# A change to a kernel

A Trainium2 kernel in raw Bass. Each change is traced through the code before it is run; then its result is given, and at the end why.

## The inputs

From the reference program:

~~~python
D_MODEL = 1024
BATCH = 1
SEQ = 1024
DEPTH = 2
N_MEM = 256
EPS = 1e-6
CHUNK = 64
CONV_W = 4
GLA_HEADS = 4
GLA_DK = 64
GLA_DV = 128
GLA_KEY = GLA_HEADS * GLA_DK
GLA_VAL = GLA_HEADS * GLA_DV
GLA_GATE_RANK = 16
GLA_GATE_NORM = 16.0
LRU_WIDTH = D_MODEL // 2
LRU_BLOCKS = 4
LRU_BLOCK = LRU_WIDTH // LRU_BLOCKS
LRU_C = 8.0
AB_IN = 2 * GLA_KEY + 2 * GLA_VAL + GLA_GATE_RANK + 2 * LRU_WIDTH
AB_MIX = GLA_VAL + LRU_WIDTH
GDN_HEADS = 8
GDN_DK = 128
GDN_DV = 128
GDN_KEY = GDN_HEADS * GDN_DK
GDN_VAL = GDN_HEADS * GDN_DV
GDN_CONV_CH = 2 * GDN_KEY + GDN_VAL
GDN_IN = GDN_CONV_CH + GDN_VAL + 2 * GDN_HEADS
XA_HEADS = 4
XA_DH = D_MODEL // XA_HEADS
D_FF = 4 * D_MODEL
N_EVEN = (DEPTH + 1) // 2
N_ODD = DEPTH // 2
kernel_name = "hybrid_gla_rglru_gdn_memxattn_block"
F32 = jnp.float32
~~~

The reference program's inputs, by name, type and shape:

~~~text
x: float32 [1, 1024, 1024]
mem: float32 [1, 256, 1024]
mix_pre_g: float32 [2, 1024]
mix_post_g: float32 [2, 1024]
ab_w_in: float32 [1, 1024, 2576]
gla_gk_w2: float32 [1, 16, 256]
gla_gk_b: float32 [1, 256]
gla_norm_g: float32 [1, 128]
lru_conv_w: float32 [1, 4, 512]
lru_conv_b: float32 [1, 512]
lru_w_a: float32 [1, 4, 128, 128]
lru_b_a: float32 [1, 512]
lru_w_x: float32 [1, 4, 128, 128]
lru_b_x: float32 [1, 512]
lru_lambda: float32 [1, 512]
ab_w_out: float32 [1, 1024, 1024]
gdn_w_in: float32 [1, 1024, 4112]
gdn_conv_w: float32 [1, 4, 3072]
gdn_a_log: float32 [1, 8]
gdn_dt_bias: float32 [1, 8]
gdn_norm_g: float32 [1, 128]
gdn_w_out: float32 [1, 1024, 1024]
xa_pre_g: float32 [2, 1024]
xa_mem_g: float32 [2, 1024]
xa_post_g: float32 [2, 1024]
xa_w_q: float32 [2, 1024, 1024]
xa_w_kv: float32 [2, 1024, 2048]
xa_w_o: float32 [2, 1024, 1024]
mlp_pre_g: float32 [2, 1024]
mlp_post_g: float32 [2, 1024]
mlp_w1: float32 [2, 1024, 4096]
mlp_w2: float32 [2, 4096, 1024]
~~~

## The kernel

This version passes the check below. Parts that the changes do not touch are left out, as marked.

~~~python
from contextlib import ExitStack
import concourse.bass as bass
from concourse import mybir
F32 = mybir.dt.float32
F32R = mybir.dt.float32r
U8 = mybir.dt.uint8
ALU = mybir.AluOpType
ACT = mybir.ActivationFunctionType
AX_X = mybir.AxisListType.X
ds = bass.ds
P = 128
D = 1024
# ... lines 13 to 18 left out
LEVELS = 7
# ... lines 20 to 34 left out
class Steps:
    AHEAD = 2
    def __init__(self, sem, names):
        self.sem, self.names, self.next = sem, names.split(), 0
    def credit(self, eng):
        self.eng = eng
        eng.sem_inc(self.sem, self.AHEAD * len(self.names))
    def at(self, name, i=0):
        return (i + self.AHEAD) * len(self.names) + (self.names.index(name) + 1)
    def done(self, ins, name, i=None):
        assert self.names[self.next] == name, (self.names[self.next], name)
        self.next = (self.next + 1) % len(self.names)
        ins.then_inc(self.sem, 1)
        if i is not None:
            self.eng.wait_ge(self.sem, self.at(name, i))
class Chain:
    def __init__(self, eng, sem):
        self.eng, self.sem, self.base, self.k = eng, sem, 0, 0
# ... lines 53 to 66 left out
        self.slot, self.prev, self.nth, self.after, self.lag = [], [], [], [], []
        self.at, self.by_hand = {}, set()
# ... lines 69 to 95 left out
        plan.at[name] = (len(plan.slot), len(plan.banks))
# ... lines 97 to 133 left out
def build(nc, xT, memT, wstream, lru_w, gk_w2, pvec_in, consts_in, masks_in, outT):
# ... lines 135 to 137 left out
    with ExitStack() as ctx:
        def place(name, offset, shape, dt):
            return nc.alloc_sbuf_tensor_at(name, shape, dt, offset=base + offset)
        def sem(name):
            return ctx.enter_context(nc.semaphore(name))
# ... lines 143 to 152 left out
        masks = place("masks", 124416, [P, 2 * LEVELS + 2, P], U8)
# ... lines 154 to 160 left out
        ps = ctx.enter_context(nc.psum_tensor("ps", [P, 8, HALF], F32))
# ... lines 162 to 164 left out
        DIAG, COMPACT, CAUSAL = LEVELS, LEVELS + 1, 2 * LEVELS + 1
# ... lines 166 to 177 left out
        def bank(b, n=1):
            return flat(ps[:, b:b + n, :])
        def out_of(u):
            return bank(plan.banks[u][0], len(plan.banks[u]))
        E = [slice(e * HALF, (e + 1) * HALF) for e in range(2)]
        def uh(t, e):
            return unit(t)[:, E[e]]
        def hh(t, e):
            return hres[:, t, E[e]]
        def ph(t, hl, e):
            return act[:, t, hl, E[e]]
        def col(name, k=0):
            return pvec[:, ds(k + COL[name], 1)]
        def over(ap, n):
            return ap.unsqueeze(2).to_broadcast([P, ap.shape[1], n])
        def every(ap, n):
            return ap.unsqueeze(1).to_broadcast([P, n, ap.shape[1]])
        SQ, SSQ, RSTD = 16, 18, 19
        w_in = [sem(f"w_in{s}") for s in range(4)]
        w_hi = sem("w_hi")
        w_split = sem("w_split")
        unit_done = sem("unit_done")
        evac = sem("evac")
        const_in, mask_in, x_in, m_in, lruw_in = (sem(f"{k}_in") for k in ("const", "mask", "x", "m", "lruw"))
        x_tile_in = [sem(f"x_tile{t}_in") for t in range(KT)]
        cols_set = sem("cols_set")
        act_chain, dve_chain = sem("act_chain"), sem("dve_chain")
        act_waits, dve_waits, pe_waits = sem("act_waits"), sem("dve_waits"), sem("pe_waits")
        first_sq, first_used = sem("first_sq"), sem("first_used")
        sq_done, sq_used = sem("sq_done"), sem("sq_used")
        stat_done, rstd_ready = sem("stat_done"), sem("rstd_ready")
        normed_done = sem("normed_done")
        hi_ready, act_ready = sem("hi_ready"), sem("act_ready")
        h_new = sem("h_new")
        mem_sq, mem_ssq, mem_stat, mem_rstd = sem("mem_sq"), sem("mem_ssq"), sem("mem_stat"), sem("mem_rstd")
        mem_n, mem_hi, mem_ready = sem("mem_n"), sem("mem_hi"), sem("mem_ready")
        vt_done, v_ready = sem("vt_done"), sem("v_ready")
        xa_s, xa_t, xa_v, xa_max, xa_exp, xa_norm, xa_pt, xa_o = (
            sem(f"xa_{k}") for k in ("scores", "transposed", "weighted", "max", "exp", "norm", "pt", "out"))
        hid_hi, hid_ready = sem("hid_hi"), sem("hid_ready")
        gate_ready = sem("gate_ready")
        lru_conv, lru_lam, lru_in = sem("lru_conv"), sem("lru_lam"), sem("lru_in")
        lam_exp, lru_decay, lru_gain, lru_root, lru_y = (sem("lam_exp"), sem("lru_decay"), sem("lru_gain"),
                                                         sem("lru_root"), sem("lru_y"))
        gk_log, gk_part, gk_cum = sem("gk_log"), sem("gk_part"), sem("gk_cum")
        gprep = Steps(sem("gla_prep"), "sub")
        gpool = Steps(sem("gla_pool"), "E")
        gsel = Steps(sem("gla_select"), "m0 L0 m1 L1 m2 L2 m3 L3 S")
        gexp = Steps(sem("gla_exp"), "exp stage")
        gev = Steps(sem("gla_evac"), "tr o")
        gpe = Steps(sem("gla_pe"), "tr L0 L1 L2 L3 o s")
        o_sq, o_stat, o_ln, o_rstd, o_n = (sem(f"o_{k}") for k in ("sq", "stat", "ln", "rstd", "n"))
        conv_done, silu_done = sem("conv_done"), sem("silu_done")
        z_used = sem("z_used")
        stored = [sem("stored0"), sem("stored1")]
        loaded = [[sem(f"loaded_{k}{g}") for k in "qkvz"] for g in range(2)]
        ba_t, ba_copy, ba_sig, ba_x, ba_exp, ba_g, ba_cum, ba_done = (
            sem("ba_t"), sem("ba_copy"), sem("ba_sig"), sem("ba_x"), sem("ba_exp"), sem("ba_g"), sem("ba_cum"),
# ... lines 236 to 242 stand in the diff
        pact = [Steps(sem(f"gdn_prep_act{g}"), "kc eg E rk gt sq " + " ".join(f"q{n} t{n}" for n in inv) + " zd")
                for g in range(2)]
# ... lines 245 to 251 stand in the diff
        HEADS = [(0, 0), (1, 0), (0, 1), (1, 1), (2, 0), (3, 0), (2, 1), (3, 1)]
        READY = {"mix0": 0, "out0": KT, "xq0": 2 * KT, "xo0": 4 * KT, "mlp0": 5 * KT, "mix1": 7 * KT, "xq1": 9 * KT,
                 "xo1": 11 * KT, "mlp1": 12 * KT}
        POST_A, POST_B, PRE_A, PRE_B = 2, 3, 4, 5
        def norm_no(b, which):
            return 4 * b + which
        def added(b, which):
            first = {POST_A: 7 if b in (2, 5) else 10, POST_B: 14, PRE_A: 21, PRE_B: 28}
            return 28 * b + first[which]
        def in_lin(first, *shape):
            n = 1
            for k in shape:
                n *= k
            names = "abc"[:len(shape)]
            return lin[:, first:first + n].rearrange(f"p ({' '.join(names)}) -> p {' '.join(names)}",
                                                     **dict(zip(names, shape)))
        W2, W4 = 2 * CH, 4 * CH
        gla = {
            "E": [in_lin(j * 9 * W2, 9, 2, CH) for j in range(2)],
            "QZ": [in_lin(18 * W2 + j * W4, 4, CH) for j in range(2)],
            "AT": in_lin(18 * W2 + 2 * W4, 4, CH),
            "ktok": in_lin(18 * W2 + 3 * W4, 2, CH),
            "vtok": in_lin(19 * W2 + 3 * W4, 4, CH),
            "S": in_lin(19 * W2 + 4 * W4, 2, P),
            "VS": [in_lin(20 * W2 + (4 + j) * W4, 4, CH) for j in range(2)],
            "KS": [unit(18)[:, j * W2:(j + 1) * W2].rearrange("p (h n) -> p h n", h=2) for j in range(2)],
            "QS": [unit(18)[:, (2 + j) * W2:(3 + j) * W2].rearrange("p (h n) -> p h n", h=2) for j in range(2)],
            "decay": [small[:, 308 + 2 * j:310 + 2 * j].unsqueeze(2) for j in range(2)],
        }
        gs = [{name: small[:, 192 + 48 * g + 4 * k:196 + 48 * g + 4 * k] for k, name in
               enumerate(("rk", "sq", "g", "bt", "brk", "egt", "nb", "nbeg", "egs", "oss", "ro", "eq"))} for g in range(2)]
        def halves(ap, level):
            half = CH >> (level + 1)
            v = ap.rearrange("p h (n s t) -> p h n s t", s=2, t=half)
            return v[:, :, :, 0, :], v[:, :, :, 1, :]
        T64 = [(slice(64 * t, 64 * t + 64), slice(64 * t, 64 * t + 64)) for t in range(2)]
        Xc = unit(12)[:, 0:HALF].rearrange("p (m n) -> p m n", m=GDN_H // 2)
        Zc = unit(12)[:, HALF:SEQ].rearrange("p (h n) -> p h n", h=GDN_H)
        own = sq[:, 256:320]
        Qc = [sq[:, P * g:P * g + P].rearrange("p (t m n) -> p t m n", t=2, m=2) for g in range(2)]
        Qt = [sq[:, P * g:P * g + P].rearrange("p (m n) -> p m n", m=2) for g in range(2)]
        H = [range(4 * g, 4 * g + 4) for g in range(2)]
        def hd(t, g):
            return heads(t)[:, 4 * g:4 * g + 4, :]
        def un(t, g):
            return unit(t)[:, E[g]]
        def gb(g, k):
            return bank(4 * g + k)
        def last_column(t, g):
            return hd(t, g)[:, :, CH - 1:CH].rearrange("p h o -> p (h o)")
        def upper(ap, lv):
            half = CH >> (lv + 1)
            return ap.rearrange("p h (n s t) -> p h n s t", s=2, t=half)[:, :, :, 1, :]
        def gdn_slots(link, slot, per):
            slot(None, None, None, (0, 0))
# ... lines 307 to 357 left out
        def _(pool):
            def gla_prepare(c, j):
# ... lines 360 to 362 left out
                for level in range(LEVELS):
                    b_lo, b_up = halves(b, level)
                    e_lo, e_up = halves(e[:, level], level)
# ... lines 366 to 373 left out
                for level in range(LEVELS):
                    e_lo, e_up = halves(e[:, level], level)
                    tt(e_lo, e_lo, halves(k, level)[0], ALU.mult)
                    tt(e_up, e_up, halves(q, level)[1], ALU.mult)
# ... lines 378 to 402 left out
        def _(eng):
# ... lines 404 to 473 left out
            def rest(b, gain, k0, first=2, last=KT):
# ... lines 475 to 522 left out
            def attention(layer):
# ... lines 524 to 542 left out
                rest(b, "xa_pre_g", KT * layer)
# ... lines 544 to 584 left out
            def mlp(layer):
# ... lines 586 to 588 left out
                rest(b, "mlp_pre_g", KT * layer, 2, 4)
                for k in range(4):
                    hidden(u, k, h0)
                rest(b, "mlp_pre_g", KT * layer, 4)
# ... lines 593 to 627 left out
                else:
                    boundary(b, "mix_pre_g", KT, plan.at["mix1"][1], total, lambda: None)
                    rest(b, "mix_pre_g", KT)
# ... lines 631 to 683 left out
                    eng.wait_ge(gsel.sem, gsel.at("S", c - 2))
# ... lines 685 to 704 left out
                eng.wait_ge(gsel.sem, gsel.at("S", NCH - 1))
# ... lines 706 to 721 left out
            def mixer1():
# ... lines 723 to 776 left out
                def loads(g, p):
                    eng.wait_ge(pdve[g].sem, pdve[g].at("at", p - 1))
# ... lines 779 to 782 left out
                def key_squares(g, p):
                    eng.wait_ge(pdve[g].sem, pdve[g].at("sc", p - 1))
                    eng.wait_ge(ppe[g].sem, ppe[g].at("kt", p))
# ... lines 786 to 790 left out
                def query_squares(g, p):
                    eng.wait_ge(fdve[g].sem, fdve[g].at("sv", p - 1))
                    eng.wait_ge(ppe[g].sem, ppe[g].at("qt", p))
# ... lines 794 to 800 left out
                def state_decay(g, p):
                    eng.wait_ge(fdve[g].sem, fdve[g].at("sv", p - 1))
                    eng.wait_ge(ppool[g].sem, ppool[g].at("qg", p - 1))
                    eng.wait_ge(pdve[g].sem, pdve[g].at("m", p))
# ... lines 805 to 826 left out
                def level(g, p, n):
                    eng.wait_ge(ppe[g].sem, ppe[g].at(f"q{n}", p))
                    if n == LEVELS - 2:
                        copy = A(Qt[g], gb(g, 0)[:, 0:P].rearrange("p (m n) -> p m n", m=2), ACT.Copy)
                    else:
                        copy = A(Qc[g], ps[:, 4 * g:4 * g + 2, 0:64].rearrange("p t (m n) -> p t m n", m=2), ACT.Copy)
                    pact[g].done(copy, f"q{n}")
                    eng.wait_ge(ppe[g].sem, ppe[g].at(f"t{n}", p))
                    pact[g].done(A(Xc[:, 2 * g:2 * g + 2, :], gb(g, 2)[:, 0:2 * P].rearrange("p (m n) -> p m n", m=2),
                                   ACT.Copy), f"t{n}")
# ... lines 837 to 840 left out
                def slot(inverse, old, fin, prep):
                    if fin:
                        load(3, *fin)
                    if inverse:
                        level(*inverse, 0)
                    if prep:
                        key_squares(*prep)
                    if inverse:
                        level(*inverse, 1)
# ... lines 850 to 855 left out
                    if inverse:
                        level(*inverse, 2)
# ... lines 858 to 861 left out
                    if inverse and not (isinstance(inverse[1], int) and inverse[1] == NCH - 1):
                        loads(inverse[0], inverse[1] + 1)
                    if inverse:
                        level(*inverse, 3)
                        level(*inverse, 4)
# ... lines 867 to 870 left out
                    if inverse:
                        level(*inverse, 5)
                        diagonal(*inverse)
# ... lines 874 to 916 left out
        def _(eng):
# ... lines 918 to 1338 left out
                    eng.wait_ge(gsel.sem, gsel.at("S", c - 1))
# ... lines 1340 to 1362 left out
            def mixer1():
# ... lines 1364 to 1438 left out
                def differences(g, p):
                    on_pool(ppool[g], "kd", p - 1)
                    on_pe(ppe[g], "grow", p)
                    link(TT(hd(6, g), over(gs[g]["g"], CH), heads_of(gb(g, 0)), ALU.subtract))
                    pdve[g].done(STT(out=un(6, g), in0=un(6, g), scalar=-1.0, in1=un(6, g), op0=ALU.mult, op1=ALU.min), "m")
# ... lines 1444 to 1446 left out
                def factors(g, p):
# ... lines 1448 to 1450 left out
                    pdve[g].done(TT(gs[g]["nbeg"], gs[g]["nb"], gs[g]["egt"], ALU.mult), "sc")
                def values_(g, p):
                    on_pe(ppe[g], "vt", p)
                    pdve[g].done(TT(hd(9, g), heads_of(gb(g, 2)), over(gs[g]["brk"], P), ALU.mult), "vb")
                def matrix(g, p):
                    on_pe(ppe[g], "g", p)
# ... lines 1457 to 1459 left out
                    pdve[g].done(last, "mn")
                def seed(g, p):
                    on_pe(ppe[g], "z", p)
                    met()
                    at = (LEVELS - 2) % 2 * 64
                    pairs = masks[:, COMPACT + (LEVELS - 2) // 2, at:at + 64]
                    pdve[g].done(V.copy_predicated(Zc[:, 4 * g:4 * g + 4, :], every(pairs, 4),
                                                   gb(g, 1)[:, 0:256].rearrange("p (h n) -> p h n", h=4)), "z")
                def scores(g, p):
                    on_pool(ppool[g], "LT", p)
                    on_pe(ppe[g], "qk", p)
                    pdve[g].done(TT(un(11, g), gb(g, 2), un(5, g), ALU.mult), "at")
                def level(g, p, n):
                    lv = LEVELS - 2 - n
                    w = 32 if lv else 64
                    on_pe(ppe[g], f"x{n}", p)
                    met()
                    for o in range(2):
                        hs = slice(4 * g + o, 4 * g + 4, 2)
                        data = gb(g, o)[:, 0:2 * w]
                        if lv:
                            new = upper(Zc[:, hs, :], lv)
                            at = (lv - 1) % 2 * 64
                            mask = upper(masks[:, COMPACT + (lv - 1) // 2, at:at + 64].unsqueeze(1), lv) \
                                .to_broadcast(list(new.shape))
                            copy = V.copy_predicated(new, mask, data.rearrange("p (m n t) -> p m n t", m=2,
                                                                               t=new.shape[3]))
                        else:
                            copy = V.tensor_copy(heads(13)[0:64, hs, 64:P], data[0:64].rearrange("p (m n) -> p m n", m=2))
                    pdve[g].done(copy, f"z{n}")
                def rhs(g, c):
                    on_pe(fpe[g], "ks", c)
                    for k in range(4):
                        last = STT(out=hd(9, g)[:, k, :], in0=gb(g, 3)[:, k * P:(k + 1) * P],
                                   scalar=gs[g]["nbeg"][:, k:k + 1], in1=hd(9, g)[:, k, :], op0=ALU.mult, op1=ALU.add)
                    fdve[g].done(last, "r")
                def next_scalars(g, c):
                    fdve[g].done(scalars(g, c if isinstance(c, int) and c == NCH - 1 else c + 1), "st")
                def kept_scalars(g, c):
                    TS(gs[g]["eq"], gs[g]["sq"], EPS * P, EPS * EPS * P, ALU.mult, ALU.add)
                    fdve[g].done(V.tensor_copy(gs[g]["egs"], last_column(4, g)), "sv")
                def state(g, c):
                    on_pe(fpe[g], "o", c)
                    for k in range(4):
                        s = hd(15, g)[:, k, :]
                        last = STT(out=s, in0=s, scalar=gs[g]["egs"][:, k:k + 1], in1=gb(g, 0)[:, k * P:(k + 1) * P],
                                   op0=ALU.mult, op1=ALU.add)
                    fdve[g].done(last, "s")
                def output_squares(g, c):
                    on_act(fact[g], "osq", c)
                    fdve[g].done(STT(out=gs[g]["oss"], in0=gs[g]["oss"], scalar=1.0 / P, in1=gs[g]["eq"], op0=ALU.mult,
                                     op1=ALU.add), "ss")
                def output_scaled(g, c):
                    on_act(oact[g], "ro", c)
                    odve[g].done(TT(hd(19, g), heads_of(gb(g, 3)), over(gs[g]["ro"], P), ALU.mult), "o2")
                def result(g, c):
                    on_pe(ope[g], "ot", c)
                    eng.wait_ge(loaded[g][3], 16 * c + 16)
                    odve[g].done(STT(out=un(19, g), in0=gb(g, 3), scalar=col("gdn_norm_g"), in1=un(3, g), op0=ALU.mult,
                                     op1=ALU.mult), "res")
                def result_lo(g, c):
                    on_act(oact[g], "hi", c)
                    odve[g].done(TT(act[:, 4 * g:4 * g + 4, 1, ds(c * CH, CH)], hd(19, g),
                                    act[:, 4 * g:4 * g + 4, 0, ds(c * CH, CH)].bitcast(F32), ALU.subtract), "lo")
                def slot(inverse, old, fin, prep):
                    if inverse:
                        level(*inverse, 0)
                    if prep:
                        differences(*prep)
                    if old:
                        output_scaled(*old)
                    if inverse:
                        level(*inverse, 1)
                    if prep:
                        identity(*prep)
                    if inverse:
                        rhs(*inverse)
                        level(*inverse, 2)
                    if prep:
                        factors(*prep)
                        matrix(*prep)
                    if inverse:
                        level(*inverse, 3)
                    if old:
                        result(*old)
                    if prep:
                        values_(*prep)
                    if inverse:
# ... lines 1548 to 1565 stand in the diff
                        result_lo(*old)
                for g in range(2):
                    scalars(g, 0).then_inc(gdn_first, 1)
                gdn_slots(link, slot, 8)
                output_scaled(0, NCH - 1)
                result(0, NCH - 1)
                state(1, NCH - 1)
                output_squares(1, NCH - 1)
                result_lo(0, NCH - 1)
                output_scaled(1, NCH - 1)
                result(1, NCH - 1)
                result_lo(1, NCH - 1)
                split_lo(plan.at["out1"][0] + 3)
            for s in (gsel, *pdve, *fdve, *odve):
                s.credit(eng)
            eng.wait_ge(const_in, 32)
            for n in range(3):
                split_lo(n)
            first_lo()
            eng.wait_ge(mask_in, 16)
            link(V.tensor_copy(masks[:], unit(14, 2).rearrange("p (m n) -> p m n", n=P)))
            decay_rates()
            mixer0()
            for layer in range(2):
                if layer:
                    mixer1()
                mixer_out(layer)
                attention(layer)
                mlp(layer)
        @block.tensor
        def _(eng):
            mm, tr = nc.tensor.matmul, nc.tensor.transpose
            link = Chain(eng, None)
            def met():
                eng.sem_inc(pe_waits, 1)
            def of_act(kt, hl, e):
                return act[:, kt, hl, E[e]]
            def of_hid(kt, hl, e):
                return hid[:, kt, hl, E[e]]
            def of_mem(kt, hl, e):
                return memhl[:, hl, kt * N_MEM:(kt + 1) * N_MEM]
            def units(pairs, e, rhs=of_act, kts=KT, first=0, width=HALF, ready=None, after=None, i=0, di=0):
                for kt in range(kts):
                    if ready:
                        eng.wait_ge(*ready(kt))
                    for n, u in pairs:
                        if kt == 0:
                            eng.wait_ge(w_split, 2 * MLP_T * i + (n + 1))
                            if plan.need[u] >= 0:
                                eng.wait_ge(evac, di * i + (plan.need[u] + 1))
                        s, at = plan.slot[n], first + kt * P
                        for hl, xp in ((0, 0), (0, 1), (1, 0)):
                            last = mm(out_of(u)[:, 0:width], (wlo if hl else whi)[s][:, at:at + P], rhs(kt, xp, e),
                                      start=kt == hl == xp == 0, stop=kt == kts - 1 and hl == 1)
                        if kt == kts - 1:
                            last.then_inc(unit_done, 1)
                    if after and kt in after:
                        after[kt]()
            def both_halves(n, u, i=0):
# ... lines 1625 to 1628 left out
                for kt in range(KT):
                    for hl, xp in ((0, 0), (0, 1), (1, 0)):
                        for e in range(2):
                            last = mm(out_of(u)[:, E[e]], (wlo if hl else whi)[s][:, kt * P:(kt + 1) * P],
                                      act[:, kt, xp, E[e]], start=kt == hl == xp == 0, stop=kt == KT - 1 and hl == 1)
                last.then_inc(unit_done, 1)
            def first_pair(n, u):
                eng.wait_ge(w_split, n + 2)
                for kt in range(KT):
                    eng.wait_ge(act_ready, kt + 1)
                    for j in range(2):
                        for hl, xp in ((0, 0), (0, 1), (1, 0)):
                            for e in range(2):
                                last = mm(out_of(u + j)[:, E[e]],
                                          (wlo if hl else whi)[plan.slot[n + j]][:, kt * P:(kt + 1) * P],
                                          act[:, kt, xp, E[e]], start=kt == hl == xp == 0,
                                          stop=kt == KT - 1 and hl == 1)
                        if kt == KT - 1:
# ... lines 1647 to 1663 left out
            def value_transposes(layer):
                eng.wait_ge(evac, plan.at[f"out{layer}b"][1])
                vt = unit(10, 2)
                for m in range(2):
                    for t in range(KT):
                        at = t * N_MEM + m * P
                        last = tr(bank(4 + 2 * m + t // 4)[:, (t % 4) * P:(t % 4 + 1) * P], vt[:, at:at + P], ident)
# ... lines 1671 to 1675 left out
            def first_half(name, b, after):
                n, u = plan.at[name]
                stage = READY[name.split(".")[0]]
                def ready(kt):
                    return act_ready, stage + kt + 1
# ... lines 1681 to 1683 left out
                for k in (0, 2):
                    units([(n + k, u + 4 + k), (n + k + 1, u + 5 + k)], 1,
                          ready=lambda kt: (act_ready, stage + KT + kt + 1), after=after[k // 2])
            def mixer_out(layer):
                n, u = plan.at[f"out{layer}"]
                if not layer:
                    def ready(kt):
                        return act_ready, READY["out0"] + kt + 1
# ... lines 1692 to 1705 left out
            def attention(layer):
# ... lines 1707 to 1712 left out
                def scores(i):
                    h, e = HEADS[i]
                    eng.wait_ge(evac, u + 2 * i + 2)
                    if i == 0:
                        eng.wait_ge(v_ready, 4 * (layer + 1))
                    else:
                        eng.wait_ge(xa_exp, k8 + i)
                    if i == 1:
                        eng.wait_ge(rstd_ready, norm_no(b, PRE_B))
                    for j in range(4):
                        for d in range(XA_T):
                            last = mm(bank(4, 2)[:, j * N_MEM:(j + 1) * N_MEM], uh(10 + i % 2, d)[:, j * P:(j + 1) * P],
                                      kk[:, XA_T * h + d, :], start=d == 0, stop=d == 1)
                    last.then_inc(xa_s, 1)
# ... lines 1727 to 1748 left out
                def two(i):
                    weighted(i)
                    scores(i + 1)
                first_half(f"xq{layer}", b, [{3: lambda: scores(0)}, {3: pre_b, KT - 1: lambda: two(0)}])
# ... lines 1753 to 1762 left out
                units([(n + k, ux + k) for k in range(3)], 0, ready=lambda kt: (act_ready, stage + kt // 2 + 1),
# ... lines 1764 to 1766 left out
                for k in (0, 2):
                    units([(n + k, ux + 4 + k), (n + k + 1, ux + 5 + k)], 1,
                          ready=lambda kt: (act_ready, stage + 4 + kt // 2 + 1),
# ... lines 1770 to 1774 left out
            def mlp(layer):
# ... lines 1776 to 1778 left out
                def down(n, u, h, g=0, per=0, after=None):
                    for e in range(2):
                        for k in range(4):
                            for o in range(2):
                                def ready(kt):
                                    return hid_ready, 8 * g + (h + 4 * e + kt + 1)
# ... lines 1785 to 1804 left out
            def mixer0():
# ... lines 1806 to 1832 left out
                def chunk(c, j):
# ... lines 1834 to 1839 left out
                    for pair in range(4):
# ... lines 1841 to 1844 left out
                        for lv in range(2):
                            level = 2 * pair + lv
                            for h in range(GLA_H):
                                par, hp = h % 2, h // 2
                                rows = slice(64 * par, 64 * par + 64)
                                lhs = e[rows, level, hp, :] if level < DIAG else ks[rows, hp, :]
                                rhs = e[rows, level, hp, :] if level < DIAG else q[rows, hp, :]
# ... lines 1852 to 1855 left out
                    eng.wait_ge(gsel.sem, gsel.at("S", c - 1))
# ... lines 1857 to 1861 left out
                        last = mm(o, gla["vtok"][:, h, :], gla["AT"][:, 2 * par + hp, :], start=False, stop=True)
                    gpe.done(last, "o")
                    for h in range(GLA_H):
                        par, hp = h % 2, h // 2
                        last = mm(ps[64 * par:64 * par + 64, 7, hp * P:(hp + 1) * P],
                                  gla["ktok"][:, hp, 64 * par:64 * par + 64], gla["vtok"][:, h, :], start=True,
                                  stop=True)
                    gpe.done(last, "s")
                def body(i):
                    for j in range(2):
                        chunk(2 * i + j, j)
                link.loop(NCH // 2, 0, body)
                eng.wait_ge(gsel.sem, gsel.at("S", NCH - 1))
                for h in range(GLA_H):
                    eng.wait_ge(o_sq, h + 1)
                    if h >= 2:
                        eng.wait_ge(o_ln, h - 1)
                    for half in range(2):
                        at = slice(half * HALF, (half + 1) * HALF)
                        last = mm(bank(4 + 2 * (h % 2), 2)[:, at], ones, unit(4 + h)[:, at], start=True, stop=True)
                    last.then_inc(o_stat, 1)
            def mixer1():
                first_half("mix1", 2, [None, {3: lambda: stat(2, PRE_B)}])
                n0, u0 = plan.at["mix1b"]
                for k in range(3):
                    both_halves(n0 + k, u0 + k)
                eng.wait_ge(evac, u0 + 1)
                transposes(heads_of(bank(4, 2)), heads(7), NCH).then_inc(ba_t, 1)
                for k in range(3, 9):
                    both_halves(n0 + k, u0 + k)
                eng.wait_ge(ba_g, 1)
                mm(bank(6)[:, 0:64], tri, unit(9)[:, 512:576], start=True, stop=True).then_inc(ba_cum, 1)
                def head(i):
                    for k in range(9, 13):
                        both_halves(n0 + k, u0 + k, i)
                link.loop(GDN_H - 3, 0, head)
                def on(steps, name, i):
                    eng.wait_ge(steps.sem, steps.at(name, i))
                K, R, M, AT, Z, S, VN, KD, QG = (heads(t) for t in (1, 9, 10, 11, 13, 15, 16, 17, 18))
                def each(out, lhs, rhs, g, start=True, stop=True):
                    for h in H[g]:
                        last = mm(out[:, (h % 4) * P:(h % 4 + 1) * P], lhs[:, h, :], rhs[:, h, :], start=start, stop=stop)
                    return last
                def turned(out, src, g):
                    for h in H[g]:
                        last = tr(out[:, (h % 4) * P:(h % 4 + 1) * P], src[:, h, :], ident)
                    return last
                def decays(g, p):
                    if isinstance(p, int) and p == 0:
                        eng.wait_ge(gdn_first, g + 1)
                    else:
                        on(fdve[g], "st", p - 1)
                    on(pdve[g], f"z{LEVELS - 2}", p - 1)
                    for k in range(4):
                        last = mm(gb(g, 0)[:, k * P:(k + 1) * P], gs[g]["g"][:, k:k + 1].to_broadcast([P, P]), ident,
                                  start=True, stop=True)
                    ppe[g].done(last, "grow")
                def raw_keys(g, p):
                    eng.wait_ge(loaded[g][1], 16 * p + 16)
                    ppe[g].done(turned(gb(g, 1), heads(1), g), "kt")
                def raw_queries(g, p):
                    eng.wait_ge(loaded[g][0], 16 * p + 16)
                    ppe[g].done(turned(gb(g, 2), heads(0), g), "qt")
                def raw_values(g, p):
                    eng.wait_ge(loaded[g][2], 16 * p + 16)
                    on(pact[g], "sq", p)
                    ppe[g].done(turned(gb(g, 2), heads(2), g), "vt")
                def gram(g, p):
                    on(pact[g], "kc", p)
                    ppe[g].done(each(gb(g, 1), K, K, g), "g")
                def scores(g, p):
                    on(pdve[g], "vb", p)
                    ppe[g].done(each(gb(g, 2), K, heads(0), g), "qk")
                def seed(g, p):
                    on(pdve[g], "mn", p)
                    met()
                    for h in H[g]:
                        for r, at in T64:
                            last = mm(gb(g, 1)[r, 64 * (h % 4):64 * (h % 4) + 64], M[r, h, at], ident[r, at], start=True,
                                      stop=True)
                    ppe[g].done(last, "z")
                def state_keys(g, c):
                    on(fdve[g], "s", c - 1)
                    on(odve[g], "o2", c - 1)
                    fpe[g].done(each(gb(g, 3), K, S, g), "ks")
                def new_values(g, c):
                    on(fdve[g], "r", c)
                    on(pact[g], "zd", c)
                    on(pdve[g], f"z{LEVELS - 2}", c)
                    on(odve[g], "res", c - 1)
                    fpe[g].done(each(gb(g, 3), Z, R, g), "vn")
                def state_update(g, c, more=True):
                    on(fact[g], "vn", c)
                    on(ppool[g], "kd", c)
                    if more:
                        on(pact[g], "eg", c + 1)
                    fpe[g].done(each(gb(g, 0), KD, VN, g), "su")
                def output(g, c, first):
                    on(fdve[g], "s", c - 1)
                    for h in H[g][first:first + 2]:
                        o = gb(g, 3)[:, (h % 4) * P:(h % 4 + 1) * P]
                        mm(o, QG[:, h, :], S[:, h, :], start=True, stop=False)
                        last = mm(o, AT[:, h, :], VN[:, h, :], start=False, stop=True)
                    if first:
                        fpe[g].done(last, "o")
                def output_transposes(g, c):
                    on(odve[g], "o2", c)
                    if not (isinstance(c, int) and c == NCH - 1):
                        on(fdve[g], "r", c + 1)
                    ope[g].done(turned(gb(g, 3), heads(19), g), "ot")
                def products(g, n):
                    lv = LEVELS - 2 - n
                    for m in range(2):
                        for t, (r, at) in enumerate(T64):
                            for o, (ro, _) in enumerate(T64):
                                h = 4 * g + 2 * m + o
                                if lv:
                                    last = mm(gb(g, t)[ro, 32 * m:32 * m + 32], M[r, h, at],
                                              upper(Zc[r, h:h + 1, :], lv)[:, 0], start=True, stop=True)
                                elif t:
                                    last = mm(gb(g, 0)[ro, 64 * m:64 * m + 64], M[r, h, 0:64], Zc[r, h, :], start=True,
                                              stop=True)
                    return last
                def updates(g, n):
                    lv = LEVELS - 2 - n
                    for m in range(2):
                        for t, (r, at) in enumerate(T64):
                            for o, (ro, _) in enumerate(T64):
                                if lv:
                                    last = mm(gb(g, o)[r, 32 * m:32 * m + 32], Xc[ro, 2 * g + m, at], Qc[g][ro, t, m, :],
                                              start=True, stop=True)
                                elif not t:
                                    last = mm(gb(g, o)[r, 64 * m:64 * m + 64], Xc[ro, 2 * g + m, at], Qt[g][ro, m, :],
                                              start=True, stop=True)
                    return last
                def level(g, p, n, between):
                    on(pdve[g], f"z{n - 1}" if n else "z", p)
                    if n == 0:
                        on(fdve[g], "s", p - 1)
                    met()
                    ppe[g].done(products(g, n), f"q{n}")
                    if n == 0:
                        on(pdve[g], "at", p)
                    for m in range(2):
                        first = 4 * g + 2 * m
                        last = tr(gb(g, 2)[:, P * m:P * m + P], flat(Zc[:, first:first + 2, :]), ident)
                    ppe[g].done(last, f"t{n}")
                    between()
                    on(pact[g], f"t{n}", p)
                    met()
                    ppe[g].done(updates(g, n), f"x{n}")
                def slot(inverse, old, fin, prep):
                    def raw():
                        if prep:
                            raw_keys(*prep)
                            raw_queries(*prep)
                    def valued():
                        if fin:
                            new_values(*fin)
                    def squared():
                        if prep:
                            gram(*prep)
                    def turned_outputs():
                        if old:
                            output_transposes(*old)
                        if prep:
                            raw_values(*prep)
# ... lines 2029 to 2038 stand in the diff
                            between()
                        if n == 0 and prep:
                            decays(*prep)
                        if n == 1 and inverse:
                            state_keys(*inverse)
                        if n == 2 and fin:
                            state_update(*fin, more=prep)
# ... lines 2046 to 2052 stand in the diff
                output_transposes(0, NCH - 1)
                for g in range(2):
                    on(odve[g], "lo", NCH // 2 - 1)
                on(odve[0], "res", NCH - 1)
                units([(n, u)], 0)
                state_update(1, NCH - 1, more=False)
                output(1, NCH - 1, 0)
                output(1, NCH - 1, 2)
                units([(n + 1, u + 1)], 0)
                units([(n + 2, u + 2)], 0)
                output_transposes(1, NCH - 1)
                units([(n + 3, u + 3)], 0)
                for g in range(2):
                    on(odve[g], "lo", NCH - 1)
                for k in range(4):
                    units([(n + k, u + 4 + k)], 1, after={3: lambda: mem_stat_(1)} if k == 0 else None)
            for s in (gpe, *ppe, *fpe, *ope):
                s.credit(eng)
            eng.wait_ge(const_in, 32)
            mixer0()
            for layer in range(2):
                if layer:
                    mixer1()
                mixer_out(layer)
                attention(layer)
                mlp(layer)
def host_arrays(x):
    import numpy as np
    def block(w):
        full = np.zeros((D, P), w.dtype)
        full[:, :w.shape[1]] = w
        return full.reshape(KT, P, P).transpose(1, 0, 2).reshape(P, D)
    def blocks(w):
        return [block(w[:, n:n + P]) for n in range(0, w.shape[1], P)]
    def vector(v):
        return v.reshape(-1, P).T
    w_in, stream = x["ab_w_in"][0], []
    q, k, v, g, lr, lx, lg = np.split(w_in, [256, 512, 1024, 1536, 1552, 2064], axis=1)
    stream += blocks(lx) + blocks(lg) + blocks(lr) + blocks(v) + blocks(g) + blocks(q) + blocks(k)
    out0 = x["ab_w_out"][0]
    outs = [np.concatenate([out0[512:], out0[:512]]), x["gdn_w_out"][0]]
    for layer in range(2):
        if layer:
            w = x["gdn_w_in"][0]
            for h in range(GDN_H):
                if h == 1:
                    stream += blocks(w[:, 4 * GDN_H * P:])
                for kind in range(4):
                    at = kind * GDN_H * P + h * P
                    stream += blocks(w[:, at:at + P])
        out = blocks(outs[layer])
        stream += out[:4] + blocks(x["xa_w_kv"][layer]) + out[4:] + blocks(x["xa_w_q"][layer])
        stream += blocks(x["xa_w_o"][layer])
        w1, w2 = x["mlp_w1"][layer], x["mlp_w2"][layer]
        for g in range(MLP_G):
            rows = slice(g * MLP_T * P, (g + 1) * MLP_T * P)
# ... lines 2109 to 2120 left out
    for level in range(LEVELS):
        half = P >> (level + 1)
# ... lines 2123 to 2127 left out
    compact += [np.zeros((P, P), bool)] * (LEVELS - 1 - len(compact))
# ... lines 2129 to 2147 left out
~~~

## The check

Each version is built for the chip and then run in the instruction-level simulator with its race detector on. The run must end, and the outputs must be finite and agree with the reference within bounds. A version can fail by a data race, a semaphore race, a deadlock, NaN or inf, wrong values, a read of memory that it has not written, or a refusal by the build. The simulator fills memory that was never written with NaN and refuses most reads of bytes that still belong to an earlier tile.

## Change 1, to the kernel above

~~~diff
--- before.py
+++ after.py
@@ -236,7 +236,7 @@
             sem("ba_done"))
         inv = range(LEVELS - 1)
         gdn_first = sem("gdn_first")
-        ppe = [Steps(sem(f"gdn_prep_pe{g}"), "kt qt grow g vt z qk " + " ".join(f"q{n} t{n} x{n}" for n in inv))
+        ppe = [Steps(sem(f"gdn_prep_pe{g}"), "kt qt grow g vt qk z " + " ".join(f"q{n} t{n} x{n}" for n in inv))
                for g in range(2)]
         fpe = [Steps(sem(f"gdn_fin_pe{g}"), "ks vn su o") for g in range(2)]
         ope = [Steps(sem(f"gdn_out_pe{g}"), "ot") for g in range(2)]
@@ -245,7 +245,7 @@
         fact = [Steps(sem(f"gdn_fin_act{g}"), "vn osq") for g in range(2)]
         oact = [Steps(sem(f"gdn_out_act{g}"), "ro hi") for g in range(2)]
         ppool = [Steps(sem(f"gdn_prep_pool{g}"), "LT qg kd") for g in range(2)]
-        pdve = [Steps(sem(f"gdn_prep_dve{g}"), "m sc mn vb z at " + " ".join(f"z{n}" for n in inv)) for g in range(2)]
+        pdve = [Steps(sem(f"gdn_prep_dve{g}"), "m sc mn vb at z " + " ".join(f"z{n}" for n in inv)) for g in range(2)]
         fdve = [Steps(sem(f"gdn_fin_dve{g}"), "r st sv s ss") for g in range(2)]
         odve = [Steps(sem(f"gdn_out_dve{g}"), "o2 res lo") for g in range(2)]
         out_done = sem("out_done")
@@ -1548,18 +1548,16 @@
                         level(*inverse, 4)
                     if fin:
                         state(*fin)
-                    if inverse:
-                        next_scalars(*inverse)
-                        kept_scalars(*inverse)
                     if prep:
+                        scores(*prep)
                         seed(*prep)
                     if inverse:
                         level(*inverse, 5)
+                        next_scalars(*inverse)
+                        kept_scalars(*inverse)
                     if fin:
                         output_squares(*fin)
-                    if prep:
-                        scores(*prep)
-                    else:
+                    if not prep:
                         for k in range(3):
                             split_lo(plan.at["out1"][0] + k)
                     if old:
@@ -2029,10 +2027,10 @@
                     def rest():
                         if fin:
                             output(*fin, 2)
-                    def scored():
+                    def seeded():
                         if prep:
-                            scores(*prep)
-                    for n, between in zip(inv, (raw, valued, squared, turned_outputs, rest, scored)):
+                            seed(*prep)
+                    for n, between in zip(inv, (raw, valued, squared, turned_outputs, rest, seeded)):
                         if inverse:
                             level(*inverse, n, between)
                         else:
@@ -2046,7 +2044,7 @@
                         if n == 3 and fin:
                             output(*fin, 0)
                         if n == 4 and prep:
-                            seed(*prep)
+                            scores(*prep)
                 gdn_slots(link, slot, 0)
                 n, u = plan.at["out1"]
                 new_values(1, NCH - 1)
~~~

### Trace

1. Hunks in order:
   - `ppe` names become `... g vt qk z`, swapping `qk` and `z`. This touches semaphores `gdn_prep_pe{g}`.
   - `pdve` names become `m sc mn vb at z`, swapping `at` and `z`. This touches `gdn_prep_dve{g}`.
   - Vector `slot`: `scores` then `seed` follow `state(*fin)`. `next_scalars` and `kept_scalars` move after `level(*inverse, 5)`, and `split_lo` keeps its no-prep condition. Touched are unit 11, Zc and `gs`.
   - Tensor closure six becomes `seeded`, writing `gb(g,1)`.
   - Tensor `n == 4` now issues `scores`, writing `gb(g,2)`.

2. Do the `done` assertions hold? Tensor prep order is kt, qt (n=0), grow, g (n=2), vt (n=3), qk (after level 4), z (inside level 5), then q0 in the next slot. Vector order is m, sc, mn, vb, at, z, then z0. Both match the new strings. The prologue slot `(None, None, None, (0, 0))` runs the closures bare in the same order. `fdve` still goes r, st, sv for the inverse group, then s, ss when it is fin. The assertions close.

3. Numbers: `ppe` has 7+18=25 names. For p=0, qk is 2*25+6=56 and z is 57; for p=1 they are 81 and 82. For p=7 they are 231 and 232. `pdve` has 12 names, so at is 29 and z 30 for p=0, and 113 and 114 for p=7. Totals per trip are unchanged, and each semaphore has the same sole producer.

4. Does an old wait on the later name lose cover? `loads` waits `at` of p-1, which no longer implies z. It refills the raw q/k/v data, whose last printed Tensor read in the prep slot is `each(gb(g, 2), K, heads(0), g)`; at follows qk. Seed reads M (heads 10) and `ident`, not those. Level 0 waits `on(pdve[g], "z", p)` before products, and z now implies at. That suspicion closes.

5. Bank `gb(g,2)` of the prep group: vt is read by Vector `values_`, and scores waits `on(pdve[g], "vb", p)`. Vector issues vb before its level 4, while Tensor issues qk after level 4, so the wait is satisfiable. The next writer is the level 0 transposes, behind `on(pdve[g], "at", p)`.

6. Bank `gb(g,1)`: gram output is read by `matrix`, and seed waits `mn`. Seed now sits between t5 and x5 of the other group, whose banks are in the other set of four. Next products write `gb(g,1)` only after z. The 64-row pieces of seed write their own partition halves, and its neighbours target other banks. No collision appears.

7. AT (unit 11) is overwritten earlier. Is fin's output still reading it? `output(*fin, 2)` runs in `rest` inside level 4, and qk is issued after level 4. Matmuls complete in program order on TensorE, as the Trainium skill's TensorE page states, so qk implies the read is over; `state` also waited for `o`. For p=0 there is no fin.

8. Deadlock? Tensor: z4 wait, q5, t5, seed (needs mn, long past), ACT t5, x5. Vector: state (o), scores (qk, LT), seed (z), level 5 (x5). Tensor reaches qk and z without anything Vector does after z4. ACT's `sq` precedes vt, hence all its prep steps through sq precede level 4. The Pool lines for LT are left out; the printed names put LT first, and no printed dependency needs this slot's sv or x5. No cycle is shown.

9. Late `st` and `sv`: decays waits st of p-1, and `query_squares` and `state_decay` wait sv of p-1. With alternating groups these belong to the following slot, so Vector still reaches them first. For p=0, Tensor uses `gdn_first`.

10. The skill warns that VectorE program order does not make a same-engine read-after-write safe. `kept_scalars` used to precede z5, which Tensor waits on. Now `egs` is read by `state` in the next slot after `on_pe(fpe[g], "o", c)`. Tensor by then has waited for z0 through z3, incremented after those writes. `eq` is read later still. For the final group, `output_scaled(0)` and `result(0)` follow the writes; Tensor waits `on(odve[0], "res", NCH - 1)` before `state_update(1)` and output, so o again covers them. `gs["g"]` reaches `differences` through st, grow and `on_pe`.

11. Identity to seed on Zc: mn follows identity, Tensor seed waits mn, and Vector seed waits z. Seed to level 0 is covered by z. Linked-instruction counts per slot look unchanged, since calls only move under the same conditions; the bodies of `scalars` and `met` are left out.

12. The riskiest new access is the early write of AT, closed by qk following output on TensorE. The next is delayed `egs`, closed by the z0..z3 chain. Operands, engines and sizes are unchanged. With no fault found in the printed lines, the forecast is a pass; the remaining risk lies in left-out Pool and ACT waits.

Verdict before the run: it passes the check (chance of passing: 85 in 100).

### Result

The version failed with a data race.

~~~text
PsumBankConflict: PSUM bank conflict (core 0): PE WRITE(ps) and the earlier DVE READ(ps) both use PSUM bank 1, partitions 0-31, and nothing orders them: the earlier instruction is DVE instruction #1159 and engine PE is only synchronized with DVE instructions through #1157.
Prior Instruction I-5968 : DVE TensorCopy out=[dt.float32@work_69_set+13504:[[20480, 64], [256, 2], [1, 64]]] in=[dt.float32@ps_set+512:[[4096, 64], [1, 128]]]  update:S[gdn_prep_dve0]++1
Current Instruction I-13328 :  PE Matmult wait:S[loaded_k0]>=32 out=[dt.float32@ps_set+512:[[4096, 128], [1, 128]]] in=[dt.float32@consts_64_set:[[384, 128], [1, 128]], dt.float32@work_69_set+1024:[[20480, 128], [1, 128]]] start_tensor_calc=True stop_tensor_calc=True is_transpose=True tile_size=(128, 128) tile_position=(0, 0) 
~~~

## Trying a fix

The prior line is Vector's `level(0, 0, 5)` copy with `o` 1, reading bank 1 and raising `gdn_prep_dve0` to 2*12+12=36. The current line is `raw_keys(0, 1)`, whose transpose writes `gb(0, 1)` behind only `loaded_k0` >= 32. It runs inside Tensor's `level(1, 0, 0)`. That level waits `at` of group 1, and `scores` used to follow level 5 on Vector, so `at` covered the copy. The change puts `scores` before `level(*inverse, 5)`, where `seed` already stood: `at` 29 and `z` 30 both precede #1159, which fits coverage ending at #1157. The `z5` wait in `decays` comes after the transpose. The key transpose needs its own wait on `z5` of p-1. Placed there, it protects bank 1 and keeps the new order; `gb(g, 2)` and `gb(g, 3)` have their own waits.

~~~diff
--- before.py
+++ after.py
@@ -1916,4 +1916,5 @@
                     ppe[g].done(last, "grow")
                 def raw_keys(g, p):
+                    on(pdve[g], f"z{LEVELS - 2}", p - 1)
                     eng.wait_ge(loaded[g][1], 16 * p + 16)
                     ppe[g].done(turned(gb(g, 1), heads(1), g), "kt")
~~~

The transpose now waits for `gdn_prep_dve0` >= 36 at p=1, the increment carried by the racing copy. At p=0 the wait asks for 24, which the credit supplies. Vector's `z5` needs only `x5`, already issued by Tensor in the preceding slot, so no cycle arises. No increment or step count changes. The remaining risk is another access formerly covered by the late `at`, likely in a left-out Pool or ACT wait; printed bank reuses have cover. Chance of passing: 83 in 100.

The patched version passed the check.

The pass confirms that the one added wait removes the reported race and builds no deadlock in the simulator; the patched version was not run on a chip. It cures the fault and keeps the whole change, giving up the overlap of `raw_keys` and `raw_queries` with Vector's level 5 copies. "needs only `x5`" is too narrow: Vector first passes `on_pool(ppool[g], "LT", p)` in `scores`. The `z5` wait in `decays` is now redundant. "`gb(g, 2)` and `gb(g, 3)` have their own waits" is loose for `raw_queries`, which waits only for its load: in the printed lines its bank is covered by Tensor's earlier wait for ACT's `t5` of that group, before `x5`.

## Why change 1 failed

The deciding rule is the check's, and the Trainium skill's PSUM page agrees: TensorE and VectorE on one bank and quadrant at once raise `PSUM_COLLISION`, without arbitration, and readers mostly get wrong data. Before the change, Tensor's level 0 wait for `at` protected the read, because Vector signalled `at` after level 5. On a chip the version can raise that error and read wrong data when the two overlap; it was not run there.

The trace in hindsight. Step 4 asked whether waits on the renamed steps lose cover, but tested only orderings within the prepared group. Step 5 quoted `on(pdve[g], "at", p)` for `gb(g,2)` alone. Step 6 said "Next products write `gb(g,1)` only after z" and passed over the next slot's kt transposes, which write bank 1 of the other group before that group's own next products. It closed with "No collision appears" without listing every writer after x5.

The printed `slot` bodies and `raw_keys` were enough to show it, given the alternation of groups that step 9 uses; the schedule inside `gdn_slots` is left out. Step 9 followed `st` and `sv` across slots but not z5. Step 12 therefore named the wrong riskiest access and placed the remaining risk in left-out lines. The checks of AT and `egs` stand.

To carry over. Include the other group's in the next slot, and name the wait or chain of waits that still covers each.
